# A change to a kernel

A Trainium2 kernel in Tile. Each change is traced through the code before it is run; then its result is given, and at the end why.

## The inputs

From the reference program:

~~~python
D_MODEL = 1024
BATCH = 1
SEQ = 512
DEPTH = 2
N_A = DEPTH // 2
N_B = DEPTH - N_A
N_HEADS = 16
HEAD_DIM = D_MODEL // N_HEADS
CONV_W = 31
FFN_DIM = 2816
FFN_CONV_W = 3
PLE_DIM = 256
Q_BLOCK = 128
LN_EPS = 1e-5
DN_ALPHA = (2.0 * DEPTH) ** 0.25
DN_BETA = (8.0 * DEPTH) ** -0.25
DEPTH_2 = 1
HEAD_DIM_2 = 64
ROPE_DIM = HEAD_DIM_2 // 4
ROPE_THETA = 500000.0
DIFF_HEADS = 4
DIFF_V_DIM = 2 * HEAD_DIM_2
NSA_HEADS = 8
NSA_KV_HEADS = 2
NSA_GROUP = NSA_HEADS // NSA_KV_HEADS
N_BRANCH = 3
CMP_BLOCK = 32
CMP_STRIDE = 16
CMP_HIDDEN = 4 * HEAD_DIM_2
SEL_BLOCK = 64
SEL_TOP_N = 16
WINDOW = 512
D_FF = 2816
SEL_Q_CHUNK = 64
MIX_WIDTH = DIFF_HEADS * DIFF_V_DIM + NSA_HEADS * HEAD_DIM_2
IN_SIZES = (DIFF_HEADS * 2 * HEAD_DIM_2, DIFF_HEADS * 2 * HEAD_DIM_2, DIFF_HEADS * DIFF_V_DIM,
            NSA_HEADS * HEAD_DIM_2) + (NSA_KV_HEADS * HEAD_DIM_2,) * 6 + (NSA_HEADS * N_BRANCH,)
IN_WIDTH = sum(IN_SIZES)
EPS = 1e-6
NEG_INF = -1e30
FORCE_SCORE = 1e9
def setup_inputs(seed=0):
    out = dict(first_inputs(seed))
    for name, value in second_inputs(seed + 1).items():
        if name != "x":
            out[name + "_2"] = value
    return out
def setup_inputs(seed=0):
    import zlib
    import numpy as np
    out = dict(_drawn_inputs(seed))
    spreads = {}
    factors = {'a_pw1_b': 4.302,
     'a_ln_g': 4.801,
     'a_ln_b': 4.452,
     'ffn_conv_b': 6.452,
     'lambda_k2_2': 40.875,
     'cmp_pe_k_2': 25.554,
     'a_pw2_b': 3.458}
    for name, (base, spread) in spreads.items():
        noise = np.random.default_rng([zlib.crc32(name.encode()), seed]).standard_normal(out[name].shape)
        drawn = base * np.exp(spread * noise) if base else spread * noise
        out[name] = jnp.asarray(drawn.astype(out[name].dtype))
    for name, factor in factors.items():
        out[name] = (out[name] * factor).astype(out[name].dtype)
    return out
~~~

## The kernel

This version passes the check below. Parts that the changes do not touch are left out, as marked.

~~~python
import math
from contextlib import ExitStack, contextmanager
import numpy as np
import concourse.bass as bass
import concourse.tile as tile
from concourse import mybir
from concourse.masks import make_identity
from concourse._compat import with_exitstack
F32 = mybir.dt.float32
F32R = mybir.dt.float32r
BF16 = mybir.dt.bfloat16
AF = mybir.ActivationFunctionType
OP = mybir.AluOpType
AX = mybir.AxisListType
P = 128
S = 512
D = 1024
F = 2816
ND = D // P
WCOLS = 4 * 264
# ... lines 21 to 32 stand in the diff
OUT_FULL = 5
CWP = (0, 1, 0, 1)
DMAX, DMIN = 20.0, -1.3
LATE = 300
GELU = -2 * math.sqrt(2 / math.pi)
PATTERNS = {4: "zzfuufzuufuzfufu", 7: "zzfuufzuufzufzufuzfz", 0: "uufufuufuu"}
ORDER = ("n00", "n01", "n10", "n11", "t0", "n20", "n21", "t1", "n30", "t2", "n31", "t3")
REST = ("t0", "v0", "q0 free", "q2", "t0 free", "t1", "q1 free", "q3", "t1 free", "t2", "v0 free", "v1", "t2 free", "t3")
WPRIO = 400
ZM, ZN, QB = 7, (1,), 3
LATE2 = 0
CPRIO = 50
# ... lines 45 to 48 left out
CONV_W = 31
# ... lines 50 to 52 left out
A = (0, 256)
B = (256, 512)
FULL = (0, 512)
VEC = {}
def _vec_cols():
    at = 0
    for name, n in (
        ("pw1_b", 16), ("dw_w", ND * CONV_W), ("dw_b", ND), ("aln_g", ND), ("aln_b", ND),
# ... lines 61 to 65 left out
    ):
        VEC[name] = at
        at += n
    return at
NVEC = _vec_cols()
@with_exitstack
def body(ctx: ExitStack, tc: tile.TileContext, ins, outs, stop=99):
    nc = tc.nc
    PSUM = bass.MemoryType.PSUM
    cst = ctx.enter_context(tc.tile_pool(name="cst", bufs=1))
    wst = ctx.enter_context(tc.tile_pool(name="wst", bufs=3))
    wsp = ctx.enter_context(tc.tile_pool(name="wsp", bufs=NW))
    resp = ctx.enter_context(tc.tile_pool(name="res", bufs=1))
    tmp = ctx.enter_context(tc.tile_pool(name="tmp", bufs=2))
# ... lines 80 to 85 stand in the diff
    def banks(**kinds):
        with ExitStack() as es:
            for t, n in kinds.items():
                setattr(Pools, t, es.enter_context(tc.tile_pool(name=f"ps_{t}", bufs=n, space=PSUM, reuse_waits="tile")))
            yield
            for t in kinds:
                setattr(Pools, t, None)
    def bank(kind, name):
        if kind == "mm" and Pools.mx:
            Pools.mturn += 1
            if Pools.mturn % 3:
                kind = "mx"
        return getattr(Pools, kind).tile([P, S], F32, name=name, tag=kind)
    @contextmanager
    def more_weights(n, turn=0):
        with tc.tile_pool(name="wx", bufs=n, reuse_waits="tile") as Pools.more:
            Pools.extra, Pools.turn = n, turn
            yield
            Pools.extra = 0
    @contextmanager
    def dense():
        Pools.mturn = 0
        with banks(mx=4), tc.tile_pool(name="nrm", bufs=2, reuse_waits="tile") as Pools.nrm:
            yield
    def sbuf(name, side="left"):
        return tc.tile_pool(name=name, bufs=1, reuse_waits="tile", side=side)
    def mmps(name):
        return bank("mm", name)
# ... lines 114 to 117 left out
    def wstage(src, nk=8):
        w = wst.tile([P, WCOLS], F32, name="w", tag="w")
        n = nk * src.shape[-1]
        nc.sync.dma_start(w[:, :n].rearrange("p (k b) -> p k b", k=nk), src)
        return w[:, :n]
    def wsplit(w, nk=8, eng=None, place=None, gain=None):
        n = w.shape[-1]
        if gain is not None:
            wk = w.rearrange("p (k b) -> p k b", k=nk)
            nc.gpsimd.tensor_mul(wk, wk, gain.unsqueeze(2).to_broadcast([P, nk, n // nk]))
        if place:
            h, l = place
        else:
            pool = wsp if Pools.turn % (NW + Pools.extra) < NW else Pools.more
            Pools.turn += 1
            h = pool.tile([P, WCOLS], F32R, name="wh", tag="wh")
            l = pool.tile([P, WCOLS], F32R, name="wl", tag="wl")
        nc.scalar.activation(h[:, :n], w, AF.Copy)
        (eng or nc.vector).tensor_sub(l[:, :n], w, h[:, :n])
# ... lines 137 to 143 stand in the diff
            for c in (A, B):
                gemm(acc, w, xs, c, k0, start, stop)
            return
        h, l = w
        s = slice(*c)
        n = len(xs)
        for k, (xh, xl) in enumerate(xs):
            nc.tensor.matmul(acc[:, s], h[:, k0 + k, :], xh[:, s], start=start and k == 0, stop=False, **kw)
            nc.tensor.matmul(acc[:, s], h[:, k0 + k, :], xl[:, s], start=False, stop=False, **kw)
            nc.tensor.matmul(acc[:, s], l[:, k0 + k, :], xh[:, s], start=False, stop=stop and k == n - 1, **kw)
    def split(dst, src, c=FULL, eng=None):
        s = slice(*c)
        nc.scalar.activation(dst[0][:, s], src[:, s], AF.Copy)
        (eng or nc.vector).tensor_sub(dst[1][:, s], src[:, s], dst[0][:, s])
    vec = cst.tile([P, NVEC], F32, name="vec")
    nc.sync.dma_start(vec, ins["vec"])
    for name in ("f1post", "f2post"):
        g = vec[:, VEC[name]:VEC[name] + ND]
        nc.vector.tensor_scalar_mul(g, g, 0.5)
    ident = cst.tile([P, P], F32, name="ident")
    make_identity(nc, ident)
# ... lines 165 to 171 left out
    def v(name, i=0):
        return vec[:, VEC[name] + i: VEC[name] + i + 1]
    res = [resp.tile([P, S], F32, name=f"res{m}", tag=f"res{m}") for m in range(ND)]
    xs = [(resp.tile([P, S], F32R, name=f"xh{m}", tag=f"xh{m}"),
           resp.tile([P, S], F32R, name=f"xl{m}", tag=f"xl{m}")) for m in range(ND)]
    def rstd_cols(var, out):
        nc.gpsimd.tensor_tensor(out, var, neghalf[:, :2], op=OP.pow)
# ... lines 179 to 184 left out
                first(i)
            if i >= lag:
                then(i - lag)
    class LayerNorm:
        def __init__(self, ys, c):
            self.ys, self.c, self.s = ys, c, slice(*c)
# ... lines 191 to 202 stand in the diff
                yr = Pools.nrm.tile([P, 256], F32R, name="yr", tag="yr", bufs=1)
                nc.scalar.activation(yr, y, AF.Copy)
                cp = auxps("cshift")
                nc.tensor.matmul(cp[:, :256], ones_r, yr, start=True, stop=True)
                self.cs = Pools.nrm.tile([P, 256], F32, name="cs", tag="cs")
                nc.scalar.activation(self.cs, cp[:, :256], AF.Copy)
        def more(self, m, y):
            if self.n == 0:
                self.first = m
                nc.scalar.activation(self.s2, y, AF.Square)
            else:
                if self.n == 1:
                    nc.gpsimd.tensor_add(self.s1, self.ys[self.first][:, self.s], y)
                else:
                    nc.gpsimd.tensor_add(self.s1, self.s1, y)
                sq = Pools.nrm.tile([P, 256], F32, name="sq", tag="sq")
                nc.scalar.activation(sq, y, AF.Square)
                nc.vector.tensor_add(self.s2, self.s2, sq)
            self.n += 1
        def finish(self):
            tp = auxps("stat")
            for i in range(4):
                s = (self.s1, self.s2)[i // 2][:, i % 2 * P:(i % 2 + 1) * P]
# ... lines 226 to 230 left out
            nc.vector.scalar_tensor_tensor(var, mq[:, 2:4], LN_EPS, var, op0=OP.add, op1=OP.subtract)
# ... lines 232 to 235 left out
            for i in range(2):
                nc.tensor.transpose(bp[:, i * P:(i + 1) * P], mq[:, i:i + 1].to_broadcast([P, P]), ident)
            for i in range(2):
                nc.tensor.transpose(bp[:, (2 + i) * P:(3 + i) * P], rs[:, i:i + 1].to_broadcast([P, P]), ident)
            self.bc = tmp.tile([P, 2, 256], F32, name="bc", tag="bc")
            nc.scalar.activation(self.bc, bp.rearrange("p (a b) -> p a b", a=2), AF.Copy)
        def normed(self, m):
            y = self.ys[m][:, self.s]
# ... lines 244 to 246 left out
    class RMSNorm:
        def __init__(self, ys, c, eng=None):
            self.ys, self.c, self.s, self.eng = ys, c, slice(*c), eng or nc.vector
            self.s2 = Pools.nrm.tile([P, 256], F32, name="s2", tag="s2")
            self.n = 0
        def add(self, m):
            y = self.ys[m][:, self.s]
            if self.n == 0:
# ... lines 255 to 262 stand in the diff
    def rms_sums(s2, nb, i):
        tp = auxps("stat")
        for j in range(nb):
            nc.tensor.matmul(tp[:, j:j + 1], s2[:, j * P:(j + 1) * P], inv[:, i:i + 1], start=j == 0, stop=j == nb - 1,
                             skip_group_check=True)
        st = tmp.tile([P, 4], F32, name="st", tag="st")
        nc.vector.tensor_scalar(st[:, :nb], tp[:, :nb], EPS, None, op0=OP.add)
        rs = resp.tile([P, 4], F32, name="rs", tag="rs", bufs=6)
        nc.gpsimd.tensor_tensor(rs[:, :nb], st[:, :nb], neghalf[:, :nb], op=OP.pow)
        return rs
    def rms_spread(rs, nb, bc):
        bp = auxps("bcast")
        for i in range(nb):
            nc.tensor.transpose(bp[:, i * P:(i + 1) * P], rs[:, i:i + 1].to_broadcast([P, P]), ident)
        nc.scalar.activation(bc, bp[:, :nb * P], AF.Copy)
    def rms_rows(s2, nb, i, bc):
        rs = rms_sums(s2, nb, i)
        rms_spread(rs, nb, bc)
        return rs
    def rms_to_res(rn, g, after):
        bc = tmp.tile([P, 256], F32, name="rb", tag="bc")
        rn.finish(bc)
        def first(m):
            t = rn.ys[m][:, rn.s]
            nc.vector.tensor_mul(t, t, bc)
            nc.vector.scalar_tensor_tensor(res[m][:, rn.s], t, v(g, m), res[m][:, rn.s], op0=OP.mult, op1=OP.add)
# ... lines 289 to 292 left out
        bc, by = None, None
# ... lines 294 to 312 left out
        with tc.high_priority(offset=LATE if rn.c is B else 0):
# ... lines 314 to 325 left out
        with tc.high_priority(offset=LATE2 if ln.c is B else 0):
            Rows.by[ln.c] = nx.finish(Rows.bc[:, ln.s])
    def tail(src, xs, evac, norm, after, nk=8, lag=8):
        na, nb = norm(A), norm(B)
        ws = {}
        for m in range(ND - lag):
            ps = mmps("pt")
            gemm(ps, wload(src(m), nk), xs)
            evac(m, ps, FULL)
            na.add(m)
            nb.add(m)
        for n, c in ((na, A), (nb, B)):
            for m in range(ND - lag, ND):
                if c is A:
                    ws[m] = wload(src(m), nk)
                ps = mmps("pt")
                gemm(ps, ws[m], xs, c)
                evac(m, ps, c)
                n.add(m)
            after(n)
    def ln_to_x(ln, g, b):
        ln.finish()
        with in_order():
          for m in range(ND):
            y = ln.normed(m)
            LayerNorm.last = nc.scalar.activation(y, y, AF.Identity, bias=v(b, m), scale=v(g, m))
            split(xs[m], ln.ys[m], ln.c, nc.gpsimd)
    def dump():
# ... lines 354 to 412 stand in the diff
                for t in range(1, CONV_W):
                    q = cp.tile([P, 256], F32, name="q", tag="q", bufs=3)
                    nc.scalar.activation(q, hp[m][:, c[0] + t:c[1] + t], AF.Copy, scale=v("dw_w", m * CONV_W + t))
                    nc.gpsimd.tensor_add(y, y, q)
            def conv_dve(m, c):
                y = ys[m][:, c[0]:c[1]]
                nc.vector.tensor_scalar(y, hp[m][:, c[0]:c[1]], v("dw_w", m * CONV_W), v("dw_b", m),
                                        op0=OP.mult, op1=OP.add)
                for t in range(1, CONV_W):
# ... lines 422 to 450 stand in the diff
                        nc.scalar.activation(y, y, AF.Silu, bias=v("aln_b", m), scale=v("aln_g", m))
                        nc.scalar.activation(xs[m][0][:, ln.s], y, AF.Copy)
                    def then(m):
                        (nc.gpsimd if m % 2 else nc.vector).tensor_sub(xs[m][1][:, ln.s], ys[m][:, ln.s], xs[m][0][:, ln.s])
                    with in_order():
                        pipeline((first, then), ND, 3)
    def conformer_out():
# ... lines 458 to 460 left out
        tail(lambda m: ins["pw2"][m], xs, evac, lambda c: LayerNorm(res, c),
             lambda ln: ln_to_x(ln, "mix_g0", "mix_b0"))
    def ffn(i, after):
        with ExitStack() as es:
            fp = es.enter_context(sbuf("ffn"))
            pxs = []
            for k in range(2):
                pt = tmp.tile([P, S], F32, name="pt", tag="sg")
                nc.sync.dma_start(pt, ins["p"][i, k])
                px = (fp.tile([P, S], F32R, name="ph", tag="ph", bufs=2), fp.tile([P, S], F32R, name="pl", tag="pl", bufs=2))
                split(px, pt)
                pxs.append(px)
            def hidden(f, c, pu, pg, hl, last):
# ... lines 474 to 476 left out
                w0 = 3 * f
                nc.scalar.activation(ct, pg[:, a:e], AF.Identity, bias=v(f"fcb{i}", f), scale=v(f"fcw{i}", w0 + 2))
                for sh in (1, 2):
                    wt = v(f"fcw{i}", w0 + 2 - sh)
# ... lines 481 to 490 left out
            def up(f, c=FULL, st=None):
                st = {} if st is None else st
                if not st:
                    st["w"] = wload(ins["gate"][i, f]), wload(ins["up"][i, f])
                    st["last"] = fp.tile([P, 2], F32, name="last", tag="last", bufs=HEAD) if c is A else None
                    hs[f] = (fp.tile([P, S], F32R, name="hh", tag="hh", bufs=10),
                             fp.tile([P, S], F32R, name="hl", tag="hl", bufs=10))
                pg, pu = mmps("pg"), mmps("pu")
                gemm(pg, st["w"][0], xs, c)
                gemm(pu, st["w"][1], xs, c)
                hidden(f, c, pu, pg, hs[f], st["last"])
                return st
# ... lines 503 to 505 left out
            for m in range(ND):
# ... lines 507 to 509 left out
                sg = tmp.tile([P, S], F32, name="sg", tag="sg")
# ... lines 511 to 530 left out
    def sticks():
        with more_weights(2), sbuf("att") as ap:
# ... lines 533 to 537 left out
            nc.gpsimd.affine_select(out=tri, in_=neg, pattern=[[-1, P]], compare_op=OP.is_ge, fill=0.0,
                                    base=0, channel_multiplier=1)
# ... lines 540 to 544 left out
            def keep_later(t):
                nc.gpsimd.affine_select(out=t, in_=t, pattern=[[1, P]], compare_op=OP.is_ge, fill=0.0,
                                        base=-1, channel_multiplier=-1)
# ... lines 548 to 553 left out
                        qk[m] = [(ap.tile([P, S], F32R, name="ah", tag=f"{t}h", bufs=QB),
                                  ap.tile([P, S], F32R, name="al", tag=f"{t}l", bufs=QB)) for t in "qk"]
# ... lines 556 to 566 left out
            def values(m, jjs=(0, 1), st=None):
# ... lines 568 to 571 left out
                for jj in jjs:
# ... lines 573 to 583 left out
                    src = pv.rearrange("p (j a b d) -> p j a b d", j=2, a=2, b=2)
                    dst = vv[m][:, 2 * jj:2 * jj + 2]
# ... lines 586 to 594 left out
            def head(m, b):
# ... lines 596 to 621 left out
                for u, n, z in zip(UNITS, WIDTH, zs):
# ... lines 623 to 633 left out
                    ah, al = att_tile("ath"), att_tile("atl")
                    nc.vector.tensor_copy(ah[:, :n], a[:, :n])
                    nc.vector.tensor_sub(al[:, :n], a[:, :n], ah[:, :n])
                    for j, at, q0 in u:
                        w = vv[m][:, j, m % 2, 128 * b:128 * b + 128]
                        for t in (ah, al):
                            nc.tensor.matmul(pav[:, q0:], w, t[:, at:at + S - q0], start=nmm == 0, stop=nmm == 7,
# ... lines 641 to 644 left out
                nc.scalar.activation(other[rows], pav[orow], AF.Copy)
                nc.vector.tensor_add(os_[m][rows], pav[rows], other[rows])
            st = [project(0, (A,)), project(1, (A,)), values(0, (0,))]
            project(0, (B,), st[0])
            project(1, (B,), st[1])
            values(0, (1,), st[2])
            for m in range(ND):
                with tc.high_priority(offset=PRIO):
# ... lines 653 to 658 left out
            for m in range(ND):
                x = tmp.tile([P, S], F32, name="x", tag="ct")
                nc.vector.tensor_add(x, xs[m][0], xs[m][1])
                split(xs[m], os_[m])
                nc.scalar.activation(res[m], x, AF.Copy, scale=ALPHA)
    def sticks_out(after):
        def evac(m, ps, c):
# ... lines 666 to 672 stand in the diff
            hs = {}
            def up(f, c=FULL, st=None):
                st = {} if st is None else st
                s = slice(*c)
                if not st:
                    st["w"] = wload(ins[f"{n}_gate"][f]), wload(ins[f"{n}_up"][f])
                    hs[f] = (fp.tile([P, S], F32R, name="hh", tag="hh", bufs=9),
                             fp.tile([P, S], F32R, name="hl", tag="hl", bufs=9))
                pg, pu = mmps("pg"), mmps("pu")
                gemm(pg, st["w"][0], xs, c)
                gemm(pu, st["w"][1], xs, c)
                ct = tmp.tile([P, S], F32, name="ct", tag="ct")[:, :c[1] - c[0]]
                nc.vector.tensor_mul(ct, pg[:, s], Rows.bc[:, s])
                swiglu.last = nc.scalar.activation(ct, ct, AF.Silu)
                nc.gpsimd.tensor_mul(ct, ct, Rows.bc[:, s])
                nc.vector.tensor_mul(ct, ct, pu[:, s])
# ... lines 689 to 695 stand in the diff
            for k0, k1 in ((0, 6), (6, 14)):
                while f < k1 + 2:
                    up(f)
                    f += 1
                for m in range(ND):
                    po = mmps("po")
                    gemm(po, wload(ins[f"{n}_down"][m][:, k0:k1], k1 - k0), [hs[k] for k in range(k0, k1)])
                    if k0 == 0:
                        nc.scalar.activation(acc[m], po, AF.Copy)
                    else:
                        nc.vector.tensor_add(acc[m], acc[m], po)
            while f < NF:
                up(f)
                f += 1
            def evac(m, ps, c):
                c = slice(*c)
                nc.vector.tensor_add(acc[m][:, c], acc[m][:, c], ps[:, c])
            tail(lambda m: ins[f"{n}_down"][m][:, 14:22], [hs[k] for k in range(14, 22)], evac,
                 lambda c: RMSNorm(acc, c), after)
    def mixer(keep):
        with sbuf("mixa") as lp, sbuf("mixb") as mp, sbuf("mixc") as lp2, sbuf("mixd") as vp, ExitStack() as until:
            mq = until.enter_context(sbuf("mixq", "right"))
            last_keys = [tuple(lp.tile([P, S], F32R, name=f"z{t}{i}", tag=f"z{t}{i}") for t in "hl") for i in range(LK)]
            os_ = res
            with tc.issue_after(swiglu.last.ins):
# ... lines 721 to 736 left out
            nc.gpsimd.affine_select(out=negf, in_=negf, pattern=[[-1, P]], compare_op=OP.is_ge, fill=-1e30,
                                    base=0, channel_multiplier=1)
# ... lines 739 to 764 left out
            class Stream:
# ... lines 766 to 768 left out
                def later(gen, n=1):
                    Stream.waiting.append([n, gen])
                @staticmethod
                def tick(flush=False):
                    for item in list(Stream.waiting):
# ... lines 774 to 779 left out
            def step():
                if fill.wait and fill.wait not in Stream.done:
                    return False
                fill.wait = None
# ... lines 784 to 786 left out
                if isinstance(x, str):
                    fill.wait = x
# ... lines 789 to 791 left out
            def fill(us):
# ... lines 793 to 797 left out
            fill.debt, fill.wait = 0.0, None
# ... lines 799 to 812 left out
            def use(i):
# ... lines 814 to 816 left out
                for n in range(len(ready), min(i + 1 + SPLIT_AHEAD, len(specs))):
                    with tc.high_priority(offset=WPRIO if n < FIRST else 0):
                        ready.append(wsplit(loaded[n], specs[n][1], gain=specs[n][2], place=specs[n][3],
                                            eng=nc.gpsimd if specs[n][4] else None))
# ... lines 821 to 849 left out
            def rows(bs, evac, js=range(4), g0=None, kind="mm", name=None):
# ... lines 851 to 861 left out
                for j in js:
# ... lines 863 to 865 left out
                    for k in range(ND):
                        wh, wl = ws[k]
                        xh, xl = xs[k]
# ... lines 869 to 881 left out
            class Softmax:
                def __init__(self, q, k, rw):
                    self.q, self.k, self.rw = q, k, rw
                    self.parts, self.at = [], 0
                def unit(self, u, n):
                    (qh, ql), (kh, kl) = ((h[self.rw], l[self.rw]) for h, l in (self.q, self.k))
                    if not self.parts:
# ... lines 889 to 894 stand in the diff
                        qs = slice(i * P, (i + 1) * P)
                        o = z[:, at:at + w]
                        nc.tensor.matmul(o, qh[:, qs], kh[:, :w], start=at == 0, stop=False, skip_group_check=True)
                        nc.tensor.matmul(o, qh[:, qs], kl[:, :w], start=False, stop=False, skip_group_check=True)
                        nc.tensor.matmul(o, ql[:, qs], kh[:, :w], start=False, stop=False, skip_group_check=True)
                        nc.tensor.matmul(z[:, at + i * P:at + (i + 1) * P], identb, negb, start=False, stop=True,
                                         skip_group_check=True)
                    p = self.full[:, self.at:self.at + n]
                    self.at += n
                    for i, at in u:
                        nc.vector.tensor_reduce(self.mx[:, i:i + 1], z[:, at:at + (i + 1) * P], axis=AX.X, op=OP.max,
                                                negate=True)
                    for i, at in u:
                        w = slice(at, at + (i + 1) * P)
                        nc.scalar.activation(p[:, w], z[:, w], AF.Exp, bias=self.mx[:, i:i + 1],
                                             accum_out=self.sm[:, i:i + 1])
                    self.parts.append(p)
                def units(self):
                    return [lambda u=u, n=n: self.unit(u, n) for u, n in zip(QUNITS, QWIDTH)]
                def factors(self):
                    self.r = tmp.tile([P, 4], F32, name="rc", tag="rc", bufs=4)
                    nc.vector.reciprocal(self.r, self.sm)
                    return self.r
                def scale(self):
                    for u, pp in zip(QUNITS, self.parts):
                        for i, at in u:
                            w = pp[:, at:at + (i + 1) * P]
                            if i in ON_POOL:
                                nc.gpsimd.tensor_mul(w, w, self.r[:, i:i + 1].to_broadcast([P, (i + 1) * P]))
                            else:
                                nc.vector.tensor_scalar_mul(w, w, self.r[:, i:i + 1])
            class Turned:
                turn = 0
                def __init__(self, p, products):
                    self.place = {i: (pp, at) for u, pp in zip(QUNITS, p.parts) for i, at in u}
                    self.products = products
                    self.out = {}
                def turn_unit(self, u, n):
                    zt = bank("zt", "zt")
                    for j, at, q0 in u:
                        for i in range(j, 4):
                            p, pa = self.place[i]
                            to = at + i * P - q0
                            nc.tensor.transpose(zt[:, to:to + P], p[:, pa + j * P:pa + (j + 1) * P], ident)
                    if len(u) > 1:
                        ah, al = last_keys[Turned.turn % LK]
                        Turned.turn += 1
                        w = slice(P, n)
# ... lines 943 to 950 stand in the diff
                    for j, at, q0 in u:
                        self.products(j, q0, ah[:, at:at + S - q0], al[:, at:at + S - q0])
                def steps(self):
                    t = [lambda u=u, n=n: self.turn_unit(u, n) for u, n in zip(UNITS, KWIDTH)]
                    m = [lambda u=u: self.times_values(u) for u in UNITS]
                    return t, m
            def pair(h, l, bufs, pool=mp):
                return tuple(pool.tile([P, S], F32R, name=n, tag=n, bufs=bufs) for n in (h, l))
# ... lines 959 to 961 left out
            def diff_value(vd):
                vh, vl = vd
                def evac(j, pv, r):
                    nc.scalar.activation(vh[:, j], pv[:, :256], AF.Copy, scale=r)
                    nc.vector.scalar_tensor_tensor(vl[:, j], pv[:, :256], r, vh[:, j], op0=OP.mult, op1=OP.subtract)
                return evac
            def nsa_value(j, pv, r):
                src = pv[:, :256].rearrange("p (b g d) -> p b g d", b=2, g=2)
                hi, lo = vn[:, j, :, 0:4:3], vn[:, j, :, 1:3]
                nc.scalar.activation(hi, src, AF.Copy, scale=r)
                for b in range(2):
                    nc.vector.scalar_tensor_tensor(lo[:, b], src[:, b], r, hi[:, b], op0=OP.mult, op1=OP.subtract)
                if j == 3:
                    nc.vector.tensor_scalar(gates, gates, -1.0, 80.0, op0=OP.mult, op1=OP.min)
# ... lines 976 to 978 left out
            def compress(i, b, bw):
# ... lines 980 to 982 left out
                def evac(ps):
# ... lines 984 to 987 left out
                    for g in range(2):
                        src = xr[64 * g:64 * g + 64].rearrange("p (n two) -> p two n", two=2)
# ... lines 990 to 998 left out
                def offset(k0):
                    sts[k0] = tmp.tile([P, 8, 64], F32, name="st", tag="sg")
# ... lines 1001 to 1003 left out
                def parts(k0):
                    hls[k0] = hl = lp2.tile([P, 4, 2, 64], F32R, name="sthl", tag="sthl", bufs=2)
# ... lines 1006 to 1067 left out
            def compressed(q, t, out):
                zc = zps("zc")
# ... lines 1070 to 1094 left out
                zt = bank("zt", "zt")
# ... lines 1096 to 1101 left out
            def diff_job(h):
# ... lines 1103 to 1114 left out
                def use_():
# ... lines 1116 to 1124 left out
                    def norm():
                        o = os_[h]
                        nc.scalar.activation(o, pav, AF.Copy)
                        sq = tmp.tile([P, S], F32, name="osq", tag="ct")
# ... lines 1129 to 1174 left out
            def weave(job, prev, us, mark=None):
                make, use_ = job
                using, after = [], None
                if prev:
# ... lines 1179 to 1181 left out
                    using, after = [turn[0], turn[1], times[0], turn[2], times[1], times[2], end], prev[2]
                pattern = PATTERNS[len(make)]
# ... lines 1184 to 1261 left out
            def out_products():
# ... lines 1263 to 1268 left out
                for ms in OUTM:
                    cs = (A, B) if ms[0] < OUT_FULL else (A,)
# ... lines 1271 to 1284 left out
            fill.gen = products()
# ... lines 1286 to 1303 left out
            while "o3" not in Stream.done:
                step()
                Stream.tick()
            recover(3)
            while step():
                Stream.tick()
# ... lines 1310 to 1316 stand in the diff
            for m0 in range(0, full, 2):
                ps = mmps("po")
                ms = range(m0, min(m0 + 2, full))
                for m in ms:
                    o = ps[:, (m - m0) * 256:(m - m0 + 1) * 256]
                    gemm(o, w3, [tuple(t[:, s] for t in xs[3])], A, m)
                nc.vector.tensor_add(acc[:, m0:m0 + len(ms), s], acc[:, m0:m0 + len(ms), s],
                                     ps[:, :256 * len(ms)].rearrange("p (m s) -> p m s", s=256))
                for m in ms:
                    n.add(m)
            for m, w in zip(range(full, ND), ws):
                ps = mmps("po")
                for k, j in enumerate(OUT):
                    gemm(ps, w, xs[j:j + 1], c, k, start=k == 0, stop=False)
# ... lines 1331 to 1337 stand in the diff
        conformer()
        with more_weights(4):
            conformer_out()
            if stop <= 1:
                return dump()
            ffn(0, lambda ln: ln_to_x(ln, "ffn_g0", "ffn_b0"))
    if stop <= 2:
        return dump()
    with banks(z=4):
        Pools.fine = True
        sticks()
        Pools.fine = False
    with dense(), more_weights(4):
        sticks_out(lambda ln: ln_to_x(ln, "mix_g1", "mix_b1"))
        if stop <= 3:
            return dump()
        ffn(1, lambda ln: ln_then_x(ln, "ffn_g1", "ffn_b1", "f1pre"))
        if stop <= 4:
            return dump()
        swiglu("f1", lambda rn: res_then_x(rn, "f1post", None))
    if stop <= 5:
        return dump()
    keep = ExitStack()
    with banks(zt=2, z=2):
        Pools.fine = True
        out = mixer(keep)
        Pools.fine = False
    if stop == 5.5:
        return dump()
    with dense(), more_weights(4, NW):
        with keep:
# ... lines 1369 to 1375 stand in the diff
    ("mix_g0", "ln_mix_g", 0), ("mix_g1", "ln_mix_g", 1), ("mix_b0", "ln_mix_b", 0), ("mix_b1", "ln_mix_b", 1),
    ("fcw0", "ffn_conv_w", ("t", 0)), ("fcw1", "ffn_conv_w", ("t", 1)),
    ("fcb0", "ffn_conv_b", 0), ("fcb1", "ffn_conv_b", 1),
    ("ffn_g0", "ln_ffn_g", 0), ("ffn_g1", "ln_ffn_g", 1), ("ffn_b0", "ln_ffn_b", 0), ("ffn_b1", "ln_ffn_b", 1),
    ("f1pre", "ff1_norm_pre_2", None), ("f1post", "ff1_norm_post_2", None), ("mpre", "mix_norm_pre_2", None),
    ("mpost", "mix_norm_post_2", None), ("f2pre", "ff2_norm_pre_2", None), ("f2post", "ff2_norm_post_2", None),
    ("subln", "diff_subln_2", None),
)
def layout(a):
    o = {}
    def blocks(w):
        k, m = w.shape
        return np.ascontiguousarray(w.reshape(k // P, P, m // P, P).transpose(2, 1, 0, 3))
    def fm(x):
        return np.ascontiguousarray(x.T.reshape(-1, P, S))
    cols = []
    for _, src, how in VECS:
        w = a[src]
        if how == "dw":
            c = w[0].T.reshape(ND, P, CONV_W).transpose(1, 0, 2).reshape(P, -1)
        elif isinstance(how, tuple):
            c = w[how[1]].T.reshape(NF, P, 3).transpose(1, 0, 2).reshape(P, -1)
        else:
            c = w[0 if how is None else how].reshape(-1, P).T
# ... lines 1400 to 1405 stand in the diff
    for name, src in (("gate", "ffn_w_gate"), ("up", "ffn_w_up"), ("down", "ffn_w_down"),
                      ("pleg", "ple_w_gate"), ("plep", "ple_w_proj")):
        o[name] = np.stack([blocks(a[src][i]) for i in range(2)])
    o["wq"], o["wk"], o["wo"] = blocks(a["b_wq"][0]), blocks(a["kv_wk"]), blocks(a["b_wo"][0])
    o["wv"] = np.ascontiguousarray(
        a["kv_wv"].reshape(2, 4, P, 4, 256).transpose(3, 0, 2, 1, 4))
    for n, src in (("f1", "ff1"), ("f2", "ff2")):
        for t in ("gate", "up", "down"):
            o[f"{n}_{t}"] = blocks(a[f"{src}_w_{t}_2"][0])
    w = a["w_in_2"][0]
    dq, dk, dv, nq, kc, vc, ks, vs, kw, vw, gl = np.split(
        w, np.cumsum([512, 512, 512, 512, 128, 128, 128, 128, 128, 128]), axis=1)
    nq = nq.reshape(D, 2, 4, 64).transpose(0, 2, 1, 3).reshape(D, 512)
    pairs = np.r_[0:8, 16:40, 8:16, 40:64]
    dq, dk, nq, ks, kw = (t.reshape(D, -1, 64)[:, :, pairs].reshape(D, -1) for t in (dq, dk, nq, ks, kw))
    o["win"] = blocks(np.concatenate([dq, dk, nq, kc, vc, ks, kw], axis=1))
    gl = gl.reshape(D, 8, 3)
    gl = gl.transpose(0, 2, 1).reshape(D, 24)
    for name, x in (("wv0", (dv[:, :256],)), ("wv1", (dv[:, 256:],)), ("wvs", (vs, vw, gl))):
        x = np.concatenate(x, axis=1).reshape(ND, P, -1).transpose(1, 0, 2)
        for h, (k0, k1) in enumerate(KROWS[name]):
            o[f"{name}{h}"] = np.ascontiguousarray(x[:, k0:k1])
    wo = a["w_out_2"][0]
    wo = blocks(np.concatenate(
        [wo[:512], wo[512:].reshape(2, 4, 64, D).transpose(1, 0, 2, 3).reshape(512, D)], axis=0))
# ... lines 1431 to 1438 left out
    o["cw2"] = np.ascontiguousarray(np.stack(
        [np.tile(a[f"cmp_{n}_w2_2"][0].reshape(2, P, 64).transpose(1, 0, 2)[:, :, c], (1, 1, 2))
# ... lines 1441 to 1456 left out
def kernel(**inputs):
# ... lines 1458 to 1461 left out
    ins = {
# ... lines 1463 to 1471 left out
~~~

## The check

Each version is built for the chip and then run in the instruction-level simulator with its race detector on. The run must end, and the outputs must be finite and agree with the reference within bounds. A version can fail by a data race, a semaphore race, a deadlock, NaN or inf, wrong values, a read of memory that it has not written, or a refusal by the build. The simulator fills memory that was never written with NaN and refuses most reads of bytes that still belong to an earlier tile. Tile gives a tile its slot at its first write; tiles of one tag take their slots in the order in which the code first writes them, while other ready work may be reordered; a deadlock over slots is found when the kernel is built.

## Change 1, to the kernel above

~~~diff
--- before.py
+++ after.py
@@ -21,12 +21,24 @@
 NW = 4
 HEAD = 4
 PRIO = 600
+ON_PE = (4, 5, 6, 7)
+CPOOL = {(0, 256): (0, 3), (256, 512): (0,)}
+WPOOL = (1, 3, 5, 7)
+DE = "vvvv"
+DB = 3
+XB = 2
+YB = 2
+CONVP = 0
+BEH = True
+LNO = range(8)
 LK, AH, PB = 1, 3, 3
 LOAD_AHEAD, SPLIT_AHEAD = 3, 2
 GPRIO, APRIO = 400, 0
 FIRST, Y1, Y2 = 6, 3, 2
 US = 3.0
 UST = 9.0
+FREE = 4
+OPRIO, HP1, HP2 = 600, 30, 0
 XPOOL = (0, 1, 2, 3, 4, 5)
 OUT = [0, 1, 2, 4, 5, 6, 7]
 OUTM = ((0, 1), (2,), (3,), (4,), (5,), (6,), (7,))
@@ -80,6 +92,7 @@
     class Pools:
         mx = z = zt = more = nrm = None
         extra = turn = mturn = 0
+        behind = ()
         fine = False
     Pools.aux, Pools.mm = (ctx.enter_context(tc.tile_pool(name=f"ps_{t}", bufs=2, space=PSUM)) for t in ("aux", "mm"))
     @contextmanager
@@ -137,7 +150,10 @@
         return tuple(t[:, :n].rearrange("p (k b) -> p k b", k=nk) for t in (h, l))
     def wload(src, nk=8, eng=None):
         w = wstage(src, nk)
-        with tc.high_priority(offset=WPRIO):
+        with ExitStack() as es:
+            es.enter_context(tc.high_priority(offset=WPRIO))
+            for i in Pools.behind:
+                es.enter_context(tc.issue_after(i.ins))
             return wsplit(w, nk, eng)
     def gemm(acc, w, xs, c=FULL, k0=0, start=True, stop=True, **kw):
         if c is FULL and Pools.fine:
@@ -191,12 +207,15 @@
             self.s1 = Pools.nrm.tile([P, 256], F32, name="s1", tag="s1")
             self.s2 = Pools.nrm.tile([P, 256], F32, name="s2", tag="s2")
             self.n = 0
-        def add(self, m):
+        def add(self, m, sub=None):
             y = self.ys[m][:, self.s]
             if self.n == 0:
                 with tc.high_priority(offset=PRIO):
                     self.shift(y)
-            nc.vector.tensor_sub(y, y, self.cs)
+            if sub:
+                sub(y, self.cs)
+            else:
+                nc.vector.tensor_sub(y, y, self.cs)
             self.more(m, y)
         def shift(self, y):
             if self.n == 0:
@@ -255,8 +274,7 @@
                 nc.scalar.activation(self.s2, y, AF.Square)
             else:
                 sq = Pools.nrm.tile([P, 256], F32, name="sq", tag="sq")
-                nc.scalar.activation(sq, y, AF.Square)
-                self.eng.tensor_add(self.s2, self.s2, sq)
+                self.last = nc.scalar.activation(sq, y, AF.Square), self.eng.tensor_add(self.s2, self.s2, sq)
             self.n += 1
         def finish(self, bc):
             return rms_rows(self.s2, 2, 1, bc)
@@ -354,59 +372,53 @@
         for m in range(ND):
             nc.sync.dma_start(outs["out"][m], res[m])
     def conformer():
-        on_pe, on_pool = {A: (5, 6), B: (5,)}, {A: (0, 3), B: (0, 3)}
         for m in range(ND):
             nc.scalar.dma_start(res[m], ins["x"][m])
             split(xs[m], res[m])
         with more_weights(1), sbuf("conv") as cp, sbuf("convy") as yp_:
-            hp = [cp.tile([P, 30 + S], F32, name=f"hp{m}", tag=f"hp{m}") for m in range(ND)]
             ys = [yp_.tile([P, S], F32, name=f"y{m}", tag=f"y{m}") for m in range(ND)]
+            wt = cp.tile([P, len(ON_PE), 4, 36], F32, name="wt")
+            nc.sync.dma_start(wt, ins["dwt"])
+            mask = cp.tile([P, 32], F32, name="mask")
+            nc.vector.tensor_reduce(mask, ident.rearrange("p (a b) -> p b a", b=32), axis=AX.X, op=OP.add)
+            hp, yd = {}, {}
+            DENG = [nc.gpsimd if c == 'p' else nc.vector for c in DE]
             for m in range(ND):
-                nc.gpsimd.memset(hp[m][:, :30], 0.0)
                 pa, pg = mmps("pa"), mmps("pg")
                 gemm(pg, wload(ins["pw1"][8 + m]), xs)
-                gemm(pa, wload(ins["pw1"][m], eng=nc.gpsimd if m % 2 else None), xs)
+                gemm(pa, wload(ins["pw1"][m], eng=nc.gpsimd if m in WPOOL else None), xs)
                 sg = tmp.tile([P, S], F32, name="sg", tag="sg")
                 nc.scalar.activation(sg, pg, AF.Sigmoid, bias=v("pw1_b", 8 + m))
-                nc.vector.scalar_tensor_tensor(hp[m][:, 30:], pa, v("pw1_b", m), sg, op0=OP.add, op1=OP.mult)
+                if m in ON_PE:
+                    hd = cp.tile([P, 4, 136], F32, name="hd", tag="hd", bufs=2)
+                    nc.gpsimd.memset(hd[:, :, :8], 0.0)
+                    nc.vector.scalar_tensor_tensor(hd[:, :, 8:], pa.rearrange("p (n g) -> p g n", g=4), v("pw1_b", m),
+                                                   sg.rearrange("p (n g) -> p g n", g=4), op0=OP.add, op1=OP.mult)
+                    hp[m] = cp.tile([P, 4, 136], F32, name="x4", tag="x4", bufs=XB)
+                    for b in range(4):
+                        for g in range(4):
+                            nc.sync.dma_start(hp[m][32 * g:32 * g + 32, b], hd[32 * b:32 * b + 32, g])
+                else:
+                    hp[m] = cp.tile([P, 30 + S], F32, name=f"hp{m}", tag=f"hp{m}")
+                    nc.gpsimd.memset(hp[m][:, :30], 0.0)
+                    nc.vector.scalar_tensor_tensor(hp[m][:, 30:], pa, v("pw1_b", m), sg, op0=OP.add, op1=OP.mult)
                 nc.scalar.activation(res[m], res[m], AF.Identity, bias=v("pw2_b", m), scale=ALPHA)
-            def conv_pe(m, c, st=None):
-                st = {} if st is None else st
-                a0, a1 = c
-                if st:
-                    hh, hl, ds = st["h"]
-                else:
-                    hh, hl, ds = st["h"] = conv_pe_parts(m)
-                yp = mmps("yp")[:, :a1 - a0]
-                n = 0
-                for t in range(CONV_W):
-                    dh, dl = ds[t // 4]
-                    for a, b in ((dh, hh), (dh, hl), (dl, hh)):
-                        nc.tensor.matmul(yp, a[:, t % 4, :], b[:, a0 + t:a1 + t], start=n == 0, stop=n == 3 * CONV_W - 1)
-                        n += 1
-                nc.scalar.activation(ys[m][:, a0:a1], yp, AF.Identity, bias=v("dw_b", m))
-                return st
-            def conv_pe_parts(m):
-                hh = cp.tile([P, 30 + S], F32R, name="hh", tag="hh", bufs=2)
-                hl = cp.tile([P, 30 + S], F32R, name="hl", tag="hl", bufs=2)
-                nc.scalar.activation(hh, hp[m], AF.Copy)
-                nc.vector.tensor_sub(hl, hp[m], hh)
-                w0 = VEC["dw_w"] + m * CONV_W
-                wsl = vec[:, w0:w0 + CONV_W]
-                whr = cp.tile([P, CONV_W], F32R, name="whr", tag="whr")
-                wlo = cp.tile([P, CONV_W], F32, name="wlo", tag="wlo")
-                nc.scalar.activation(whr, wsl, AF.Copy)
-                nc.vector.tensor_sub(wlo, wsl, whr)
-                ds = []
-                for k0 in range(0, CONV_W, 4):
-                    nk = min(4, CONV_W - k0)
-                    ds.append([cp.tile([P, 4, P], F32R, name=t, tag=t, bufs=8) for t in ("dh", "dl")])
-                    for dst, src in zip(ds[-1], (whr.bitcast(F32), wlo)):
-                        nc.gpsimd.affine_select(
-                            out=dst[:, :nk], in_=src[:, k0:k0 + nk].unsqueeze(2).to_broadcast([P, nk, P]),
-                            pattern=[[0, nk], [-1, P]], compare_op=OP.is_equal, fill=0.0,
-                            base=0, channel_multiplier=1)
-                return hh, hl, ds
+            def conv_pe(m):
+                yp = mmps("yp")
+                i = ON_PE.index(m)
+                for b in range(4):
+                    d = cp.tile([P, 36, 32], F32, name="d", tag="d", bufs=DB)
+                    DENG[b].tensor_mul(d, mask.unsqueeze(1).to_broadcast([P, 36, 32]),
+                                       wt[:, i, b].unsqueeze(2).to_broadcast([P, 36, 32]))
+                    d = d.rearrange("p (j o) f -> p j (o f)", o=4)
+                    for j in range(9):
+                        nc.tensor.matmul(yp[:, 128 * b:128 * b + 128], d[:, j], hp[m][:, b, j:j + 128], start=j == 0, stop=j == 8)
+                z = cp.tile([P, 4, 128], F32, name="zc", tag="zc", bufs=2)
+                nc.scalar.activation(z, yp.rearrange("p (b t) -> p b t", b=4), AF.Copy)
+                yd[m] = cp.tile([P, 4, 128], F32, name="yd", tag="yd", bufs=YB)
+                for b in range(4):
+                    for o in range(4):
+                        nc.sync.dma_start(yd[m][32 * b:32 * b + 32, o], z[32 * o:32 * o + 32, b])
             def conv_pool(m, c):
                 y = ys[m][:, c[0]:c[1]]
                 nc.scalar.activation(y, hp[m][:, c[0]:c[1]], AF.Identity, bias=v("dw_b", m), scale=v("dw_w", m * CONV_W))
@@ -422,29 +434,31 @@
                     last = nc.vector.scalar_tensor_tensor(y, hp[m][:, c[0] + t:c[1] + t], v("dw_w", m * CONV_W + t), y,
                                                           op0=OP.mult, op1=OP.add)
                 return last
-            for m in on_pe[A]:
-                conv_pe(m, FULL if m in on_pe[B] else A)
+            for m in ON_PE:
+                with tc.high_priority(offset=CONVP):
+                    conv_pe(m)
             with ExitStack() as es:
                 for c in (A, B):
-                    for m in range(ND - 1):
-                        if m in on_pool[c]:
+                    for m in range(ND):
+                        if m in ON_PE:
+                            continue
+                        if m in CPOOL[c]:
                             conv_pool(m, c)
-                        elif m not in on_pe[c]:
+                        else:
                             last = conv_dve(m, c)
-                    if c is A:
+                    if c is A and BEH:
                         es.enter_context(tc.issue_after(last.ins))
             lns = {c: LayerNorm(ys, c) for c in (A, B)}
-            with tc.high_priority(offset=CPRIO):
-                for m in range(ND - 1):
-                    lns[A].add(m)
-            last = None
             for c, ln in lns.items():
-                if c is B:
-                    for m in range(ND - 1):
+                for m in LNO:
+                    if m in ON_PE:
+                        t = c[0] // 4
+                        ln.add(m, lambda y, cs: nc.vector.scalar_tensor_tensor(
+                            y.rearrange("p (t o) -> p t o", o=4), yd[m][:, :, t:t + 64].rearrange("p o t -> p t o"),
+                            v("dw_b", m), cs.rearrange("p (t o) -> p t o", o=4), op0=OP.add, op1=OP.subtract))
+                    else:
                         ln.add(m)
-                last = conv_pe(ND - 1, c, last)
                 with tc.high_priority(offset=PRIO):
-                    ln.add(ND - 1)
                     ln.finish()
                     def first(m):
                         y = ln.normed(m)
@@ -666,7 +680,7 @@
             c = slice(*c)
             nc.vector.tensor_add(res[m][:, c], res[m][:, c], ps[:, c])
         tail(lambda m: ins["wo"][m], xs, evac, lambda c: LayerNorm(res, c), after)
-    def swiglu(n, after, side="left"):
+    def swiglu(n, after, side="left", behind=()):
         with ExitStack() as es:
             ap, fp = es.enter_context(sbuf("acc", side)), es.enter_context(sbuf("swi"))
             acc = [ap.tile([P, S], F32, name=f"acc{m}", tag=f"acc{m}") for m in range(ND)]
@@ -689,7 +703,11 @@
                 nc.scalar.activation(hs[f][0][:, s], ct, AF.Copy)
                 nc.vector.tensor_sub(hs[f][1][:, s], ct, hs[f][0][:, s])
                 return st
-            st = [up(f, A) for f in range(HEAD)]
+            st = []
+            for f in range(HEAD):
+                Pools.behind = behind if f >= FREE else ()
+                st.append(up(f, A))
+            Pools.behind = ()
             for f in range(HEAD):
                 up(f, B, st[f])
             f = HEAD
@@ -889,6 +907,9 @@
                         self.mx = tmp.tile([P, 4], F32, name="mx", tag="mx", bufs=4)
                         self.sm = tmp.tile([P, 4], F32, name="sm", tag="sm", bufs=4)
                         self.full = vp.tile([P, 2 * S + 256], F32, name="p", tag="p", bufs=PB)
+                    with tc.high_priority(offset=HP1):
+                        self.unit_(u, n, qh, ql, kh, kl)
+                def unit_(self, u, n, qh, ql, kh, kl):
                     z = zps("z")
                     for i, at in u:
                         w = max((i + 1) * P, 256)
@@ -943,8 +964,9 @@
                     else:
                         ah, al = (lp2.tile([P, S], F32R, name=a, tag=a, bufs=AH) for a in ("ah", "al"))
                         w = slice(0, n)
-                    nc.scalar.activation(ah[:, w], zt[:, w], AF.Copy)
-                    nc.vector.tensor_sub(al[:, w], zt[:, w], ah[:, w])
+                    with tc.high_priority(offset=HP2):
+                        nc.scalar.activation(ah[:, w], zt[:, w], AF.Copy)
+                        nc.vector.tensor_sub(al[:, w], zt[:, w], ah[:, w])
                     self.out[u] = (ah, al)
                 def times_values(self, u):
                     ah, al = self.out[u]
@@ -1310,7 +1332,7 @@
             return out["acc"], out["w"]
     def mixer_out(acc, ws, after):
         w3 = ws.pop()
-        for c in (A, B):
+        def part(c):
             s = slice(*c)
             n = RMSNorm([acc[:, m] for m in range(ND)], c)
             full = ND if c is A else OUT_FULL
@@ -1331,7 +1353,12 @@
                 gemm(ps, w3, xs[3:4], c, m, start=False)
                 nc.scalar.activation(acc[:, m, s], ps[:, s], AF.Copy)
                 n.add(m)
-            after(n)
+            return n
+        with tc.high_priority(offset=OPRIO):
+            n = part(A)
+        mixer_out.last = n.last
+        after(n)
+        after(part(B))
     def store(rn):
         rms_to_res(rn, "f2post", (lambda m: nc.sync.dma_start(outs["out"][m][:, rn.s], res[m][:, rn.s]), lambda m: None))
     with dense():
@@ -1369,7 +1396,7 @@
             mixer_out(*out, lambda rn: res_then_x(rn, "mpost", "f2pre"))
         if stop <= 6:
             return dump()
-        swiglu("f2", store, "right")
+        swiglu("f2", store, "right", mixer_out.last)
 VECS = (
     ("pw1_b", "a_pw1_b", None), ("dw_w", "a_dw_w", "dw"), ("dw_b", "a_dw_b", None),
     ("aln_g", "a_ln_g", None), ("aln_b", "a_ln_b", None), ("pw2_b", "a_pw2_b", None),
@@ -1400,6 +1427,10 @@
         cols.append(c)
     o["vec"] = np.ascontiguousarray(np.concatenate(cols, axis=1))
     o["x"] = fm(a["x"][0])
+    w = np.pad(a["a_dw_w"][0], ((5, 3), (0, 0)))
+    at = 4 * np.arange(9)[None, :, None] + np.arange(4)[:, None, None] - np.arange(4)[None, None, :] + 3
+    w = w[at].reshape(4, 36, ND, 4, 32)[:, :, list(ON_PE)]
+    o["dwt"] = np.ascontiguousarray(w.transpose(0, 4, 2, 3, 1).reshape(P, len(ON_PE), 4, 36))
     o["pw1"] = blocks(a["a_pw1_w"][0])
     o["pw2"] = blocks(a["a_pw2_w"][0])
     o["p"] = np.stack([fm(a["p"][i, 0]) for i in range(2)])
~~~

### Trace

1. Hunks in the diff's order.
 - Constants: `ON_PE`, `CPOOL`, `WPOOL`, `DB = 3`, `XB = 2`, `YB = 2`, `LNO`, `FREE`, `OPRIO`, `HP1`, `HP2`.
 - `Pools.behind`, and `wload` entering `issue_after` for each entry.
 - `LayerNorm.add` gets `sub`; `RMSNorm.more` keeps `self.last`.
 - `conformer`: the depthwise conv of channel blocks 4 to 7 on TensorE by new tiles `wt`, `mask`, `hd` (2), `x4` (2), `d` (3), `zc` (2), `yd` (2), plus SBUF to SBUF DMAs; the LayerNorm loop is rewritten.
 - `swiglu` gets `behind`; `Softmax.unit` is split into `unit_`; `turn_unit` gets a priority; `mixer_out` is reshaped into `part`.
 - `layout`: a new array `dwt`.

2. Weights. `np.pad(..., ((5, 3), (0, 0)))` makes 39 rows. `at[g, j, o] = 4j + g - o + 3` runs from 0 to 38, so nothing is out of bounds. The tap is `4j + g - o - 2`. After the transpose to (g, c, i, b, 36) the partition is 32g + c and the last index is 4j + o. That matches `wt` [128, 4, 4, 36].

3. Input regrouping. `hd[:, g, 8 + n]` holds h at time 4n + g, and columns 0 to 7 are zeroed by `memset`. The DMAs put `hd[32b + c, g]` into `hp[m][32g + c, b]`, so 16 DMAs cover all of [128, 4, 136]. The matmul reads `hp[m][:, b, j:j + 128]`, at most column 8 + 128 = 136, in bounds. At column j + t the time is 4(j + t - 8) + g; for output time 4t + o the tap is that minus (4t + o) plus 30, which is 4j + g - o - 2. It equals step 2.

4. `mask` sums `ident[p, 32a + b]` over a, so it is 1 where p mod 32 = b. `d[p, 4j + o, f]` is mask times weight; viewed as `p j (o f)` its 128 columns give output partition 32o + f. Each `yp` slice is 128 columns, four slices in one 2 KiB bank. Does `start` of slice b = 1 damage slice 0? By the Trainium skill's PSUM page, the first flag clears bits and not data; slice 0 has finished its nine products and nothing adds to it later. The values stand.

5. `z` is [128, 4, 128] with partition 32o + f, and the DMAs write `yd[m][32b + f, o, t]`, all 128 partitions and all o. The read `yd[m][:, :, t:t + 64]` with t = 0 or 64 gives 64 × 4 = 256 values in time order, plus `dw_b`, minus `cs`. `ys[m]` for m in 4..7 is first written there, and `shift(y)` at n == 0 uses m = 0, which the vector or pool conv writes. No unwritten read appears here.

6. Slots of `x4`: four tiles, two slots. `hp[6]` needs `hp[4]` released, after the 36 matmuls of `conv_pe(4)`. Those come after pa/pg of m = 7 in the code. Does pa of 7 wait on `hp[6]`? It is evacuated into `hd`; `hd` of 6 takes the slot of `hd` of 4, freed when the DMAs into `hp[4]` end, and `hd` of 7 takes that of 5. No need of `hp[6]`. So `yp` of 4 can get its bank, and the rotation moves.

7. Slots of `d` and `zc`: each is consumed inside its own `conv_pe` call, by matmuls or DMAs that need only `yd`'s slot. They turn over as long as `yd` does.

8. Slots of `yd`: `tag="yd", bufs=YB` with `YB = 2`, four tiles for m = 4, 5, 6, 7. Readers of `yd[4]` are the A add at columns 0 to 63 and the B add at columns 64 to 127. `yd[6]`'s first DMA needs a slot, so it needs `yd[4]` or `yd[5]` finished by all its readers, the B add included. Can B's add of m = 4 run before A's add of m = 6, which needs `yd[6]`? The two are not ordered by `ys`, since they touch different halves.

9. What B's add of 4 needs. It reads `cs` of B. That is written from `cp = auxps("cshift")` in B's `shift`, at B's first add, m = 0. The definition of `auxps` is left out, but `Pools.aux` has two banks; with `mm` 2 and `mx` 4 the eight PSUM banks are all taken, so there is no room for separate two-bank tags, and cshift, stat and bcast likely share one tag.

10. Order of that tag. The loop `for c, ln in lns.items()` runs all eight A adds, then `ln.finish()` for A, which takes `auxps("stat")` and then the bank `bp`, and only then enters B. So the code order is cshift of A, stat of A, `bp` of A, cshift of B. Tiles of one tag are first written in code order, so B's cshift cannot be written before A's stat.

11. A's stat consumes `self.s1` and `self.s2` of A, sums over all m in 0..7. They include `ys[6]` and `ys[7]`, whose first writes read `yd[6]` and `yd[7]`. Closing the ring: `yd[6]` waits for a `yd` slot; that waits for B's add of 4 or 5; that waits for B's `cs`; that waits for A's stat to be written; that waits for A's add of 6; that waits for `yd[6]`. Could `high_priority` break it? Priority reorders ready work only, and nothing on this ring is ready. Nor does either early reader help: A's adds of 4 and 5 run, but each tile keeps its B reader.

12. The removed code had no such holder: `conv_pe` wrote straight into `ys`, eight separately tagged tiles, so the A and B passes shared no rotating input. The cycle comes from the new `yd` buffer.

13. Remaining places. SBUF in the `conv` pool shrinks: the removed `dh`/`dl` were 8 × 2 × 2048 bytes, against 3 × 4608 for `d`. `mixer_out.last` is a pair of instructions set by the `else` branch of `more`, and `f >= FREE` with `HEAD = 4` makes `behind` empty in the first loop, so `issue_after` is inert there. `unit_` gets all the names it uses. `OPRIO` around part A only changes priority. Nothing fails earlier.

14. Weighing: the arithmetic of the new conv holds, and no race shows. The ring over the two `yd` slots and the aux banks is closed on every schedule and is met when slots are assigned in the build, before any value exists. The forecast is a deadlock.

Verdict before the run: it deadlocks (chance of passing: 5 in 100).

### Result

The version deadlocked.

~~~text
DeadlockException: Deadlock detected!
Tile w_1951 (needed by I-1952, InstDMACopy from kernel.py::134) is waiting for a slot of tag 'w' (without tag= or offset=, a tile's tag is its name) of pool 'wst' (bufs=3); all of that tag's slots are held by w_1840, w_1877, w_1914.
Tile yd_954 (needed by I-955, InstDMACopy from kernel.py::421) is waiting for a slot of tag 'yd' (without tag= or offset=, a tile's tag is its name) of pool 'conv' (bufs=2); all of that tag's slots are held by yd_826, yd_890.
If the tiles on a line above must be live at the same time, raise bufs= for their tag or give some of them another tag.
  line 1498, in kernel: with tile.TileContext(nc, schedule_with_timeline_sim=True) as tc:
~~~

## Trying a fix

Steps 8 to 11 found it: yd_954 is the tile for m = 6, yd_826 and yd_890 those for 4 and 5, each kept by its B reader; w_1951 is likely only queued behind. All four blocks must stay live, so YB has to be 4.

~~~diff
--- before.py
+++ after.py
@@ -28,5 +28,5 @@
 DB = 3
 XB = 2
-YB = 2
+YB = 4
 CONVP = 0
 BEH = True
~~~

With four slots each `yd` tile gets its own, so A's adds of 6 and 7 no longer wait for a B reader. Two more slots cost 2 × 2048 = 4096 bytes per partition; `conv` still needs less than before the change, which held `dh` and `dl` in 32768 bytes. `x4`, `hd`, `d` and `zc` turn over on their own. The remaining risk is a second fault in left-out lines, hidden until now by the early stop. Chance of passing: 88 in 100.

The patched version passed the check.

The patched version passed, which confirms that the `yd` slots were the fault; it was not run on a chip. The patch cures it, adds no order and keeps the whole change, for 4096 bytes per partition. Taking both halves' adds block by block before either `finish()` would likely let two slots do. That `w_1951` only queued behind agrees with the pass; the ring's bank edge rests on the left-out `auxps`.

## Why change 1 failed

Deciding rule, as the check above states it: tiles of one tag are first written in code order. A slot is freed only after its tile's last reader, and here that reader sat in the B pass, behind A's `ln.finish()`. Before the change the conv wrote into `ys`, one tag per block, and only the last block's `conv_pe` inputs served both passes, with no later tile waiting for them.

On a chip. The build stops while the instructions are being ordered, so no program exists and nothing reaches a chip.

The trace in hindsight. Steps 8 to 11 decided it, and they hold: two `yd` slots, a B reader on each tile, and B's `cs` behind A's `stat`. Steps 1 and 13 misname a method: the printed `RMSNorm` sets `self.last` in `add`, not in a branch of `more`. Step 12 claims too much in saying that the A and B passes shared no rotating input: the removed `conv_pe(ND - 1, c, last)` read block 7's rotating `hh`, `hl`, `dh` and `dl` in both passes, though no later tile waited for their slots. Step 9 rests on a left-out line, the definition of `auxps`, and step 10 on the left-out assignment of `bp`. The bank count 2 + 2 + 4 = 8 supports the single tag, and the deadlock agrees with it, though the message does not print that edge. The doubts over `x4`, `d` and `zc` in steps 6 and 7 are settled: `XB = 2`, `DB = 3` and the two `zc` slots stand unchanged in the patched version. The second waiting tag, `'w'`, was not foreseen; it is likely a consequence.

To carry over. When a change puts a rotating buffer between a producer and two passes that run one after the other, count the tiles whose second-pass reader is still pending when the first pass needs the last tile; `bufs` must cover them and that last tile unless the second pass's reader can run early.
